# A change to a kernel

A Trainium2 kernel in Tile for eight cores. Each change is traced through the code before it is run; then its result is given, and at the end why.

## The inputs

From the reference program:

~~~python
D_MODEL = 1024
BATCH = 1
SEQ = 512
DEPTH = 2
SB_HEADS = 4
SB_HEAD_DIM = 128
SB_WIDTH = SB_HEADS * SB_HEAD_DIM
SB_BLOCK = 128
SSM_D_INNER = 3 * D_MODEL // 2
SSM_HEAD_DIM = 64
SSM_HEADS = SSM_D_INNER // SSM_HEAD_DIM
SSM_GROUPS = 8
SSM_STATE = 128
SSM_CONV = 4
SSM_CHUNK = 128
SSM_CONV_DIM = SSM_D_INNER + 2 * SSM_GROUPS * SSM_STATE
FFN_HIDDEN = 2816
NORM_EPS = 1e-6
DT_MIN = 1e-3
DT_MAX = 1e-1
IN_WIDTH = 3 * SB_WIDTH + SSM_D_INNER + SSM_CONV_DIM + SSM_HEADS + 2 * D_MODEL
IN_SPLITS = (
    SB_WIDTH,
    2 * SB_WIDTH,
    3 * SB_WIDTH,
    3 * SB_WIDTH + SSM_D_INNER,
    3 * SB_WIDTH + SSM_D_INNER + SSM_CONV_DIM,
    3 * SB_WIDTH + SSM_D_INNER + SSM_CONV_DIM + SSM_HEADS,
    3 * SB_WIDTH + SSM_D_INNER + SSM_CONV_DIM + SSM_HEADS + D_MODEL,
)
kernel_name = "hybrid_stickbreaking_mamba2_macaron"
_drawn_inputs = setup_float32
def setup_float32(seed: int = 0) -> dict:
    key = jax.random.key(0)
    ks = jax.random.split(key, 24)
    def dense(k, shape, fan_in):
        return jax.random.normal(k, shape, jnp.float32) * (fan_in ** -0.5)
    def gain(k, width):
        return 1.0 + 0.02 * jax.random.normal(k, (DEPTH, width), jnp.float32)
    dt = jnp.exp(jax.random.uniform(ks[8], (DEPTH, SSM_HEADS), jnp.float32,
                                    minval=math.log(DT_MIN), maxval=math.log(DT_MAX)))
    dt_bias = dt + jnp.log(-jnp.expm1(-dt))
    a_log = jnp.log(jax.random.uniform(ks[9], (DEPTH, SSM_HEADS), jnp.float32, minval=1.0, maxval=16.0))
    return {
        "x": jax.random.normal(ks[0], (BATCH, SEQ, D_MODEL), jnp.float32),
        "ffn1_norm": gain(ks[1], D_MODEL),
        "ffn1_w_up": dense(ks[2], (DEPTH, D_MODEL, 2 * FFN_HIDDEN), D_MODEL),
        "ffn1_w_down": dense(ks[3], (DEPTH, FFN_HIDDEN, D_MODEL), FFN_HIDDEN),
        "mix_norm": gain(ks[4], D_MODEL),
        "w_in": dense(ks[5], (DEPTH, D_MODEL, IN_WIDTH), D_MODEL),
        "conv_w": dense(ks[6], (DEPTH, SSM_CONV, SSM_CONV_DIM), SSM_CONV),
        "conv_b": 0.02 * jax.random.normal(ks[7], (DEPTH, SSM_CONV_DIM), jnp.float32),
        "dt_bias": dt_bias,
        "a_log": a_log,
        "d_skip": 1.0 + 0.02 * jax.random.normal(ks[10], (DEPTH, SSM_HEADS), jnp.float32),
        "ssm_norm": gain(ks[11], SSM_D_INNER),
        "w_branch_sb": dense(ks[12], (DEPTH, SB_WIDTH, D_MODEL), SB_WIDTH),
        "w_branch_ssm": dense(ks[13], (DEPTH, SSM_D_INNER, D_MODEL), SSM_D_INNER),
        "w_out": dense(ks[14], (DEPTH, D_MODEL, D_MODEL), D_MODEL),
        "ffn2_norm": gain(ks[15], D_MODEL),
        "ffn2_w_up": dense(ks[16], (DEPTH, D_MODEL, 2 * FFN_HIDDEN), D_MODEL),
        "ffn2_w_down": dense(ks[17], (DEPTH, FFN_HIDDEN, D_MODEL), FFN_HIDDEN),
        "final_norm": 1.0 + 0.02 * jax.random.normal(ks[18], (D_MODEL,), jnp.float32),
    }
def setup_float32(seed=0):
    import zlib
    import numpy as np
    out = dict(_drawn_inputs(seed))
    spreads = {}
    factors = {'ffn1_norm': 4.034,
     'conv_b': 2.958,
     'd_skip': 7.104,
     'ssm_norm': 4.299,
     'ffn2_norm': 5.583,
     'final_norm': 2.906}
    for name, (base, spread) in spreads.items():
        noise = np.random.default_rng([zlib.crc32(name.encode()), seed]).standard_normal(out[name].shape)
        drawn = base * np.exp(spread * noise) if base else spread * noise
        out[name] = __import__('jax').numpy.asarray(drawn.astype(out[name].dtype))
    for name, factor in factors.items():
        out[name] = (out[name] * factor).astype(out[name].dtype)
    return out
def setup_inputs():
    return {k: jnp.asarray(v).astype(jnp.bfloat16) for k, v in setup_float32(0).items()}
~~~

## The kernel

This version passes the check below.

~~~python
import ml_dtypes
import numpy as np
from concourse import mybir
import concourse.bass as bass
F32 = mybir.dt.float32
BF = mybir.dt.bfloat16
AF = mybir.ActivationFunctionType
OP = mybir.AluOpType
AX = mybir.AxisListType
ALL = ("core_a", "core_b", "hbm")
G = [list(range(8))]
HALF = 256
DH = 128 ** -0.5
TICK = 1 / 1950.0
HID = (118, 117, 117)
def input_shard_spec():
    return {
        "x": (None, None, ALL),
        "ffn1_norm": (None, ALL),
        "mix_norm": (None, ALL),
        "ffn2_norm": (None, ALL),
        "ffn1_w_down": (None, None, ALL),
        "ffn2_w_down": (None, None, ALL),
        "ssm_norm": (None, ALL),
        "dt_bias": (None, ALL),
        "a_log": (None, ALL),
        "d_skip": (None, ALL),
        "w_branch_sb": (None, None, ALL),
        "w_branch_ssm": (None, None, ALL),
        "final_norm": (ALL,),
        "w_out": (None, None, ALL),
    }
def constants():
    i = np.arange(128)
    ident = np.eye(128, dtype=np.float32)
    tri = (i[None, :] >= i[:, None]).astype(np.float32)
    after = (i[:, None] > i[None, :]).astype(np.float32)
    suf = -(i[:, None] >= i[None, :]).astype(np.float32)
    nt = (1.0 - tri) * -30000.0
    table = np.concatenate([ident, tri, suf, -np.ones((128, 128), np.float32), after, nt, nt, nt], axis=1)
    per_core = np.zeros((8, 128, 130), np.float32)
    for r in range(8):
        s = r % 2
        keep = (i[:, None] < 64 * s + np.arange(64)[None, :]).astype(np.float32)
        per_core[r, :, 0:64] = keep
        per_core[r, :, 64:128] = (1.0 - keep) * -30000.0
        per_core[r, :, 128] = DH * (1 - s)
        per_core[r, :, 129] = DH * s
    return table.astype(ml_dtypes.bfloat16), per_core
def kernel(tc, ins, outs):
    nc = tc.nc
    with (
        nc.allow_low_precision(reason="bf16 operands, float32 accumulation"),
        tc.sbuf_pool(name="cst", bufs=1) as cst,
        tc.sbuf_pool(name="wts", bufs=1) as wts,
        tc.sbuf_pool(name="wk", bufs=2) as wk,
        tc.psum_pool(name="ps", bufs=8) as psp,
    ):
        Kernel(tc, nc, ins, outs, cst, wts, wk, psp).run()
def flat(ap):
    return ap.rearrange("p a b -> p (a b)")
class Kernel:
    def __init__(self, tc, nc, ins, outs, cst, wts, wk, psp):
        self.tc, self.nc, self.ins, self.outs = tc, nc, ins, outs
        self.cst, self.wts, self.wk, self.psp = cst, wts, wk, psp
        self.sends = [0, 0]
        self.trigger = [None, None]
        self.before = [None, None]
        self.chores = []
        self.last_pool = None
        self.pe = 0.0
        self.loads = []
        self.early = 1000
    def psum(self):
        return self.psp.tile([128, 512], F32, name="ps", tag="ps", bufs=8)
    def t(self, shape, name, dtype=BF, bufs=None):
        if bufs is None:
            return self.wk.tile(shape, dtype, name=name, tag=name)
        return self.wk.tile(shape, dtype, name=name, tag=name, bufs=bufs)
    def mm(self, out, w, x, start, stop):
        n = 1
        for d in out.shape[1:]:
            n *= d
        self.pe += n * TICK
        self.nc.tensor.matmul(out, w, x, start=start, stop=stop)
    def act(self, out, in_, func, **kw):
        self.nc.scalar.activation(out, in_, func, **kw)
    def send(self, pieces, t, extra=False):
        stream = (t, 2 if extra else self.sends[t] % 2)
        if not extra:
            self.sends[t] += 1
            self.before[t] = self.trigger[t]
        with self.tc.collective(replica_groups=G, shared_outs=[d for d, _ in pieces], sems=len(pieces), stream=stream) as cc:
            prior = self.before[t]
            if prior is not None:
                dep = mybir.DependencyInfo(mybir.DependencyClass.NoSync, mybir.DependencyReason.DATA)
                self.tc.add_manual_dep(cc.barrier_signals[0], prior.ins.name, dep, reason="ready once the exchange before the last has landed")
            for sem, (dst, src) in zip(cc.sems, pieces):
                inc = cc.remote_dma_broadcast_einops(dst, src, remote_sem=sem, repeat="R p f -> S p R f")
                self.pool_next(cc.last_trigger)
                cc.wait_inc(sem, inc, acquire=[dst])
            self.trigger[t] = cc.last_trigger
    def pool_next(self, inst):
        if self.last_pool is not None:
            dep = mybir.DependencyInfo(mybir.DependencyClass.NoSync, mybir.DependencyReason.DATA)
            self.tc.add_manual_dep(inst.ins, self.last_pool.ins.name, dep, reason="GpSimd order")
        self.last_pool = inst
    def setup(self):
        nc, ins, cst = self.nc, self.ins, self.cst
        self.pid = nc.partition_id()
        table, per_core = constants()
        tab = nc.inline_tensor(table, name="ctab")
        pc = nc.inline_tensor(per_core, name="cpercore")
        self.xnat = cst.tile([128, 4, 128], BF, name="xnat")
        nc.sync.dma_start(out=self.xnat[:], in_=ins["x"][0].rearrange("(b p) d -> p b d", p=128))
        tb = cst.tile([128, 1024], BF, name="tb")
        nc.scalar.dma_start(out=tb[:, 0:128], in_=tab[:, 0:128])
        gc = cst.tile([128, 1], BF, name="gcol")
        nc.scalar.dma_start(out=gc[:], in_=ins["ffn1_norm"][0].unsqueeze(1))
        self.tab_rest = (tb[:, 128:1024], tab[:, 128:1024])
        self.pc = cst.tile([128, 130], F32, name="pc")
        self.pc_src = pc[bass.ds(self.pid, 1)].rearrange("o p f -> (o p) f")
        self.ones = cst.tile([128, HALF], BF, name="ones")
        nc.vector.memset(self.ones[:], 1.0)
        self.mhalf = cst.tile([128, 2], F32, name="mhalf")
        nc.vector.memset(self.mhalf[:], -0.5)
        self.ident, self.tri, self.suf, self.neg, self.after = (tb[:, 128 * i : 128 * i + 128] for i in range(5))
        self.negtri = tb[:, 640:1024]
        self.x = cst.tile([128, 512], F32, name="xres")
        self.g0 = cst.tile([128, 1], F32, name="g0")
        nc.vector.tensor_copy(self.g0[:], gc[:])
    def setup_late(self):
        nc = self.nc
        pcb = self.cst.tile([128, 128], BF, name="pcb")
        nc.vector.tensor_copy(pcb[:], self.pc[:, 0:128])
        self.keep, self.negmask = pcb[:, 0:64], pcb[:, 64:128]
    def load(self, out, in_):
        dma = self.nc.sync.dma_start(out=out, in_=in_)
        self.loads.append(dma)
        if len(self.loads) > 12:
            dep = mybir.DependencyInfo(mybir.DependencyClass.Sync, mybir.DependencyReason.DATA)
            self.tc.add_manual_dep(dma.ins, self.loads[-4 if len(self.loads) < self.early else -3].ins.name, dep, reason="few weight loads in flight")
    def load_ffn(self, pre, l):
        nc, ins, pid = self.nc, self.ins, self.pid
        wu = self.wts.tile([128, 8, 704], BF, name=f"wu_{pre}{l}", tag="wu", bufs=2)
        w = ins[pre + "_w_up"][l]
        for kk in range(4):
            for h in range(2):
                self.load(
                    out=wu[:, 2 * kk : 2 * kk + 2, 352 * h : 352 * h + 352],
                    in_=w[256 * kk : 256 * kk + 256, bass.ds(pid * 352 + 2816 * h, 352)].rearrange("(k p) c -> p k c", p=128),
                )
        wd = self.wts.tile([128, 8, 3, 128], BF, name=f"wd_{pre}{l}", tag="wd", bufs=2)
        d = ins[pre + "_w_down"][l].rearrange("(r q) c -> q r c", r=8)
        for kk in range(2):
            rr = slice(4 * kk, 4 * kk + 4)
            self.load(out=wd[0:117, rr], in_=d[0:351, rr].rearrange("(p i) r c -> p r i c", i=3))
        self.load(out=wd[117:118, :, 0, :], in_=d[351:352])
        return wu, wd
    def load_mix(self, l):
        nc, ins, pid = self.nc, self.ins, self.pid
        wi = self.wts.tile([128, 8, 1348], BF, name=f"wi{l}", tag="wi", bufs=1)
        w = ins["w_in"][l]
        hd = (pid // 2) * 128
        parts = [
            (256, pid * 192 + 3072, 256), (1088, pid * 3 + 6656, 3),
            (448, pid * 128 + 4608, 128), (576, pid * 128 + 5632, 128),
            (0, hd, 128), (128, hd + 512, 128), (960, hd + 1024, 128),
            (1091, pid * 192 + 1536, 256), (704, pid * 128 + 6680, 128), (832, pid * 128 + 7704, 128),
        ]
        for dst, src, n in parts:
            for kk in range(1 if n == 3 else 2):
                m = 8 if n == 3 else 4
                self.load(
                    out=wi[:, m * kk : m * kk + m, dst : dst + n],
                    in_=w[128 * m * kk : 128 * m * (kk + 1), bass.ds(src, n)].rearrange("(k p) c -> p k c", p=128),
                )
        wsb = self.wts.tile([128, 4, 128], BF, name=f"wsb{l}", tag="wsb")
        self.load(out=wsb[:], in_=ins["w_branch_sb"][l].rearrange("(h p) c -> p h c", p=128))
        wa = self.wts.tile([128, 8, 128], BF, name=f"wa{l}", tag="wa")
        if l == 0:
            self.wb = self.wts.tile([128, 2, 8, 128], BF, name="wb")
            nc.gpsimd.memset(self.wb[:], 0.0)
        wb = self.wb
        v = ins["w_branch_ssm"][l].rearrange("(r c) d -> c r d", c=192)
        for kk in range(2):
            self.load(out=wa[:, 4 * kk : 4 * kk + 4], in_=v[0:128, 4 * kk : 4 * kk + 4])
        self.load(out=wb[0:64, 0], in_=v[128:192])
        self.load(out=wb[64:128, 1], in_=v[128:192])
        wo = self.wts.tile([128, 8, 128], BF, name=f"wo{l}", tag="wo")
        for kk in range(2):
            self.load(out=wo[:, 4 * kk : 4 * kk + 4], in_=ins["w_out"][l, 512 * kk : 512 * kk + 512, :].rearrange("(k p) c -> p k c", p=128))
        return wi, wsb, wa, wb, wo
    def load_rows(self):
        nc, ins, pid = self.nc, self.ins, self.pid
        nc.sync.dma_start(out=self.tab_rest[0], in_=self.tab_rest[1])
        nc.sync.dma_start(out=self.pc[:], in_=self.pc_src)
        P = self.cst.tile([19, 512], BF, name="P")
        nc.vector.memset(P[:], 0.0)
        for i, n in enumerate(("ffn1_norm", "mix_norm", "ffn2_norm")):
            src = ins[n][:, :]
            nc.sync.dma_start(out=P[12 + 2 * i : 14 + 2 * i, 0:128], in_=src)
        nc.sync.dma_start(out=P[18:19, 0:128], in_=ins["final_norm"][:].unsqueeze(0))
        cw = ins["conv_w"][:, :, :].rearrange("l k c -> (l k) c")
        for lo, n, src in ((0, 8, cw), (8, 2, ins["conv_b"][:, :])):
            nc.gpsimd.dma_start(out=P[lo : lo + n, 0:192], in_=src[:, bass.ds(pid * 192, 192)])
            nc.gpsimd.dma_start(
                out=P[lo : lo + n, 256:512].rearrange("k (a c) -> k a c", a=2),
                in_=src[:, 1536:3584].rearrange("k (a c) -> k a c", a=2)[:, :, bass.ds(pid * 128, 128)],
            )
        nc.sync.dma_start(out=P[10:12, 0:192], in_=ins["ssm_norm"][:, :])
        row = self.cst.tile([128, 18], BF, name="row")
        for i, n in enumerate(("dt_bias", "a_log", "d_skip")):
            nc.sync.dma_start(out=row[:, 6 * i : 6 * i + 6], in_=ins[n][:, :].rearrange("l h -> (l h)").unsqueeze(0).to_broadcast([128, 6]))
        self.P, self.row = P, row
    def params(self):
        nc, P = self.nc, self.P
        ps = self.psum()
        for c in range(4):
            self.mm(ps[:, 19 * c : 19 * c + 19], P[:, 128 * c : 128 * c + 128], self.ident[0:19, 0:19], True, True)
        self.par = self.cst.tile([128, 4, 19], F32, name="par")
        nc.vector.tensor_copy(self.par[:], ps[:, 0:76].rearrange("p (a b) -> p a b", a=4))
        self.gain = [[self.par[:, 0, 12 + 2 * i + l : 13 + 2 * i + l] for i in range(3)] for l in range(2)]
        self.fn = self.par[:, 0, 18:19]
        self.parh = self.cst.tile([128, 4, 19], F32, name="parh")
        nc.vector.tensor_scalar(self.parh[:], self.par[:], 0.5, None, op0=OP.mult)
        n2 = self.cst.tile([128, 2], F32, name="norm2")
        for c in range(2):
            nc.vector.tensor_copy(n2[64 * c : 64 * c + 64, :], self.parh[0:64, 1, 10:12])
        self.norm2 = [n2[:, l : l + 1] for l in range(2)]
    def params_late(self):
        nc, row = self.nc, self.row
        self.setup_late()
        self.bc = self.cst.tile([128, 18], F32, name="bc")
        nc.vector.tensor_copy(self.bc[:], row[:])
        self.na = self.cst.tile([128, 6], F32, name="na")
        self.act(self.na[:], self.bc[:, 6:12], AF.Exp)
        nc.vector.tensor_scalar(self.na[:], self.na[:], -1.0, None, op0=OP.mult)
    def diag(self, out, cols, n):
        for k in range(n):
            self.chores.append(lambda k=k: self.act(out[:, k, :], self.ident, AF.Copy, scale=cols[:, k : k + 1]))
    def mix_taps(self, l):
        nc = self.nc
        dg = self.cst.tile([128, 4, 5, 128], BF, name=f"dg{l}")
        for c in range(4):
            self.diag(dg[:, c, 0:4, :], self.parh[:, c, 4 * l : 4 * l + 4], 4)
        self.diag(dg[:, :, 4, :], self.parh[:, :, 8 + l], 4)
        return dict(dg=dg, l=l, norm=self.parh[:, :, 10 + l : 11 + l])
    def mix_params(self, l, p):
        dI = self.cst.tile([128, 3, 128], BF, name=f"dI{l}")
        self.diag(dI[:], self.bc[:, 12 + 3 * l : 15 + 3 * l], 3)
        p.update(dtb=self.bc[:, 3 * l : 3 * l + 3], na=self.na[:, 3 * l : 3 * l + 3], dI=dI)
    def send_x(self, t, gain):
        nc = self.nc
        xs = self.x[:, HALF * t : HALF * t + HALF]
        m = self.t([128, 258], "xmsg")
        sq = self.t([128, HALF], "xsq")
        self.act(sq[:], xs, AF.Square)
        nc.vector.tensor_scalar(m[:, 0:HALF], xs, gain, None, op0=OP.mult)
        yield 0.9, 0
        ps = self.psum()
        for c in range(2):
            self.mm(ps[:, c : c + 1], sq[:, 128 * c : 128 * c + 128], self.ones[:, 0:1], True, True)
        self.act(m[:, 256:258], ps[:, 0:2], AF.Copy)
        g = self.t([128, 8, 258], "xg")
        self.send([(g[:], m[:])], t)
        return g
    def send_last(self, t, parts):
        nc = self.nc
        gs = []
        for c, (xb, sq) in enumerate(parts):
            m = self.t([128, 130], "lmsg")
            ps = self.psum()
            self.mm(ps[:, 0:128], xb[:], self.ident, True, True)
            self.mm(ps[:, 128:129], sq[:], self.ones[:, 0:1], True, True)
            nc.vector.tensor_copy(m[:, 0:129], ps[:, 0:129])
            g = self.t([128, 8, HALF], "hg", bufs=6)
            self.send([(g[:, :, 0:129], m[:, 0:129])], t, extra=c == 1)
            gs.append(g)
        yield 12.0 if t == 0 else 3.0
        for c, g in enumerate(gs):
            s = self.t([128, 2], "lsum", F32)
            nc.vector.tensor_reduce(s[:, 0:1], g[:, :, 128:129].rearrange("p r b -> p b r"), AX.X, OP.add)
            r = self.rsqrt(s[:, 0:1], 1.0 / 1024, "rs_l", 1)
            o = self.t([128, 8, 128], "oo")
            nc.vector.tensor_scalar(o[:, 0:6], g[:, 0:6, 0:128], r[:], None, op0=OP.mult)
            self.act(o[:, 6:8], g[:, 6:8, 0:128], AF.Copy, scale=r[:])
            lo = HALF * t + 128 * c
            (nc.sync, nc.scalar)[c].dma_start(out=self.outs[0][0, lo : lo + 128, :], in_=flat(o[:]))
    def norm_scale(self, g):
        nc = self.nc
        s = self.t([128, 2], "ssum", F32)
        nc.vector.tensor_reduce(s[:], g[:, :, 256:258].rearrange("p r b -> p b r"), AX.X, OP.add)
        return self.rsqrt(s[:], 1.0 / 1024, "rs_x")
    def rsqrt(self, s, scale, name, n=2):
        e = self.t([128, n], name + "e", F32)
        self.nc.vector.tensor_scalar(e[:], s, scale, 1e-6, op0=OP.mult, op1=OP.add)
        r = self.t([128, n], name, F32)
        self.pool_next(self.nc.gpsimd.tensor_tensor(r[:], e[:], self.mhalf[:, 0:n], op=OP.pow))
        return r
    def norm_diag(self, r):
        dgn = self.t([128, 2, 128], "dgn")
        for c in range(2):
            self.nc.vector.tensor_scalar(dgn[:, c, :], self.ident, r[:, c : c + 1], None, op0=OP.mult)
        return dgn
    def norm_row(self, dgn):
        ps = self.psum()
        for c in range(2):
            self.mm(ps[:, 128 * c : 128 * c + 128], self.ones[:, 0:128], dgn[:, c, :], True, True)
        rb = self.t([128, 1, HALF], "rb")
        self.act(rb[:, 0, :], ps[:, 0:HALF], AF.Copy)
        return rb
    def ffn(self, t, g, wu, wd, early=False, last=False):
        nc = self.nc
        r = self.norm_scale(g)
        dgn = self.norm_diag(r)
        h = self.t([128, 3, HALF], "hid")
        def gate(n, ps):
            gu = self.t([128, 2, HALF], "gu")
            nc.vector.tensor_tensor(gu[:n], ps[:n].rearrange("p (a b) -> p a b", a=2), rb[:n].to_broadcast([n, 2, HALF]), op=OP.mult)
            th = self.t([128, HALF], "silu")
            self.act(th[:n], gu[:n, 0, :], AF.Tanh, scale=0.5)
            return gu, th
        def product(i, n, gu, th):
            nc.vector.scalar_tensor_tensor(th[:n], th[:n], 1.0, gu[:n, 0, :], op0=OP.add, op1=OP.mult)
            nc.vector.tensor_tensor(h[:n, i, :], gu[:n, 1, :], th[:n], op=OP.mult)
        hg = [self.t([128, 8, HALF], "hg", bufs=6) for _ in range(3)]
        pss = []
        for i, n in enumerate(HID):
            ps = self.psum()
            pss.append(ps)
            for j in range(2):
                for k in range(8):
                    self.mm(ps[:n, HALF * j : HALF * j + HALF], wu[:, k, 352 * j + i : 352 * j + 352 : 3], g[:, k, 0:HALF], k == 0, k == 7)
                if (i, j) == ((0, 1) if early else (1, 0)):
                    rb = self.norm_row(dgn)
                    e0 = gate(HID[0], pss[0])
                if i == 2 and j == 0:
                    self.send([(hg[k][: HID[k]], h[: HID[k], k, :]) for k in range(2)], t)
                if j == 0:
                    yield 0.0
            if i == 1:
                e1 = gate(n, pss[1])
                product(0, HID[0], *e0)
                product(1, n, *e1)
            elif i == 2:
                product(2, n, *gate(n, pss[2]))
                yield 1.8, 0
                self.send([(hg[2][:n], h[:n, 2, :])], t, extra=True)
            if i < 2:
                yield 0.0
        if last:
            pq = [self.psum() for _ in range(2)]
        else:
            ps = self.psum()
        for i, n in enumerate(HID):
            yield (0.6, 0.0, 1.6)[i], 0
            if last and i == 2:
                break
            for c in range(2 if last else 0):
                for k in range(8):
                    self.mm(pq[c][:, 0:128], wd[:n, k, i, :], hg[i][:n, k, 128 * c : 128 * c + 128], i == 0 and k == 0, False)
            if last:
                continue
            for k in range(8):
                self.mm(ps[:, 0:HALF], wd[:n, k, i, :], hg[i][:n, k, :], i == 0 and k == 0, i == 2 and k == 7)
        if not last:
            self.add_x(t, ps[:, 0:HALF], 0.25)
            return
        parts = []
        for c in range(2):
            cs = slice(128 * c, 128 * c + 128)
            for k in range(8):
                self.mm(pq[c][:, 0:128], wd[: HID[2], k, 2, :], hg[2][: HID[2], k, cs], False, k == 7)
            xs = self.x[:, HALF * t + 128 * c : HALF * t + 128 * c + 128]
            nc.vector.scalar_tensor_tensor(xs, pq[c][:, 0:128], 0.25, xs, op0=OP.mult, op1=OP.add)
            xb = self.t([128, 128], "xsb")
            nc.vector.tensor_scalar(xb[:], xs, self.fn, None, op0=OP.mult)
            sq = self.t([128, 128], "lsq")
            self.act(sq[:], xs, AF.Square)
            parts.append((xb, sq))
        yield 0.7, 0
        yield from self.send_last(t, parts)
    def add_x(self, t, ps, scale):
        xs = self.x[:, HALF * t : HALF * t + HALF]
        self.nc.vector.scalar_tensor_tensor(xs, ps, scale, xs, op0=OP.mult, op1=OP.add)
    def mix_state(self, l):
        nc = self.nc
        raw = self.wk.tile([128, 4, 515], BF, name="raw", tag="raw", bufs=2)
        nc.gpsimd.memset(raw[:, :, 0:3], 0.0)
        qk = self.wk.tile([128, 2, 512], BF, name="qk", tag="qk", bufs=2)
        vn = self.wk.tile([128, 4, 128], BF, name="vn", tag="vn", bufs=2)
        return dict(raw=raw, qk=qk, vn=vn, st=None, sb=None, kv=False, end=False)
    def mixer(self, t, g, W, p, S):
        nc = self.nc
        wi = W[0]
        T0 = HALF * t
        r = self.norm_scale(g)
        dgn = self.norm_diag(r)
        def proj(ps, c0):
            for k in range(8):
                self.mm(ps, wi[:, k, c0 : c0 + 128], g[:, k, 0:HALF], k == 0, k == 7)
        def pair(c0, c1):
            ps = self.psum()
            proj(ps[:, 0:256], c0)
            yield 0.0
            proj(ps[:, 256:512], c1)
            return ps
        def scaled(dst, ps):
            nc.vector.tensor_tensor(dst, ps[:].rearrange("p (a b) -> p a b", a=2), rb[:].to_broadcast([128, 2, HALF]), op=OP.mult)
        raw = S["raw"]
        first = yield from pair(448, 576)
        yield 0.0
        ps = self.psum()
        proj(ps[:, 0:256], 256)
        rb = self.norm_row(dgn)
        scaled(raw[:, 2:4, 3 + T0 : 3 + T0 + HALF], first)
        yield 0.0
        proj(ps[:, 256:512], 384)
        scaled(raw[:, 0:2, 3 + T0 : 3 + T0 + HALF], ps)
        yield 0.0
        ps = yield from pair(0, 128)
        qk = S["qk"]
        scaled(qk[:, :, T0 : T0 + HALF], ps)
        q = self.t([128, 2, 64], "q")
        qv = qk[:, 0, T0 : T0 + HALF].rearrange("p (b i) -> p b i", b=2)
        nc.vector.tensor_scalar(q[:], qv[:, :, 0:64], self.pc[:, 128:129], None, op0=OP.mult)
        nc.vector.scalar_tensor_tensor(q[:], qv[:, :, 64:128], self.pc[:, 129:130], q[:], op0=OP.mult, op1=OP.add)
        yield 0.0
        dtr = self.t([128, 2, 3], "dtr", F32)
        zn = self.t([128, 2, 192], "zn")
        for c in range(2):
            ps = self.psum()
            for k in range(8):
                self.mm(ps[:, 0:323], g[:, k, 128 * c : 128 * c + 128], wi[:, k, 960:1283], k == 0, k == 7)
            rc = r[:, c : c + 1]
            nc.vector.scalar_tensor_tensor(dtr[:, c, :], ps[:, 128:131], rc, p["dtb"], op0=OP.mult, op1=OP.add)
            self.act(zn[:, c, :], ps[:, 131:323], AF.Copy, scale=rc)
            self.act(S["vn"][:, 2 * t + c, :], ps[:, 0:128], AF.Copy, scale=rc)
            if c == 0:
                yield 0.0
        sz = self.t([128, 2, 192], "sz")
        self.act(sz[:], zn[:], AF.Tanh, scale=0.5)
        nc.vector.scalar_tensor_tensor(sz[:], sz[:], 1.0, zn[:], op0=OP.add, op1=OP.mult)
        yield 0.0
        msg = self.t([128, 384], "ymsg")
        amsg = self.t([128, 128], "amsg")
        at = self.attention(t, q, S, amsg)
        dt = self.t([128, 2, 3], "dt", F32)
        self.act(dt[:], dtr[:], AF.Softplus)
        next(at)
        dA = self.t([128, 2, 3], "dA")
        nc.vector.tensor_tensor(dA[:], dt[:], p["na"].unsqueeze(1).to_broadcast([128, 2, 3]), op=OP.mult)
        yield 0.0
        S["kv"] = S["kv"] or t == 0
        while not S["kv"]:
            yield None
        xc = self.t([128, 4, HALF], "xc")
        def conv(i0):
            ps = self.psum()
            for i in range(i0, i0 + 2):
                o = ps[:, HALF * (i - i0) : HALF * (i - i0) + HALF]
                for k in range(4):
                    self.mm(o, p["dg"][:, i, k, :], raw[:, i, T0 + k : T0 + k + HALF], k == 0, False)
                self.mm(o, p["dg"][:, i, 4, :], self.ones[:], False, True)
            th = self.t([128, 512], "convth")
            self.act(th[:], ps[:], AF.Tanh)
            nc.vector.scalar_tensor_tensor(flat(xc[:, i0 : i0 + 2, :]), th[:], 1.0, ps[:], op0=OP.add, op1=OP.mult)
        conv(2)
        yield 0.0
        conv(0)
        yield 0.0, 0
        cps = self.psum()
        for i, m in enumerate((self.tri, self.neg, self.after)):
            self.mm(cps[:, 6 * i : 6 * i + 6], m, flat(dA[:]), True, True)
        nb = self.t([128, 2, 3], "ncum", F32)
        nc.vector.tensor_scalar(nb[:], cps[:, 0:6].rearrange("p (c h) -> p c h", c=2), -1.0, None, op0=OP.mult)
        ee = self.t([128, 3, 2, 3], "eend", F32)
        e18 = ee[:].rearrange("p k c h -> p (k c h)")
        self.act(e18[:, 0:6], cps[:, 0:6], AF.Exp)
        self.act(e18[:, 6:12], cps[:, 6:12], AF.Exp, scale=-1.0)
        self.act(e18[:, 12:18], cps[:, 12:18], AF.Exp)
        dec = self.t([128, 2, 3, 128], "dec")
        cps2 = []
        for c in range(2):
            cp = self.psum()
            cps2.append(cp)
            self.mm(cp[:, 0:384], self.ident, self.negtri, True, False)
            for h in range(3):
                self.mm(cp[:, 128 * h : 128 * h + 128], dA[:, c, h : h + 1].to_broadcast([128, 128]), self.tri, False, h == 2)
        yield 1.0, 0
        xp = self.psum()
        for c in range(2):
            cs = slice(128 * c, 128 * c + 128)
            self.mm(xp[:, 192 * c : 192 * c + 128], xc[:, 0, cs], self.ident, True, True)
            self.mm(xp[:, 192 * c + 128 : 192 * c + 192], xc[:, 1, cs], self.ident[:, 0:64], True, True)
        xb = self.t([128, 2, 3, 64], "xnat2")
        nc.vector.tensor_copy(xb[:].rearrange("p c h d -> p (c h d)"), xp[:, 0:384])
        bp = self.psum()
        cb = self.psum()
        for c in range(2):
            cs = slice(128 * c, 128 * c + 128)
            self.mm(bp[:, 128 * c : 128 * c + 128], xc[:, 2, cs], self.ident, True, True)
        for c in range(2):
            cs = slice(128 * c, 128 * c + 128)
            self.mm(cb[:, 128 * c : 128 * c + 128], xc[:, 2, cs], xc[:, 3, cs], True, True)
        bn = self.t([128, 2, 128], "bnat")
        nc.scalar.copy(flat(bn[:]), bp[:, 0:256])
        dte = self.t([128, 2, 3], "dte", F32)
        nc.vector.tensor_tensor(dte[:], dt[:], ee[:, 2], op=OP.mult)
        xe = self.t([128, 2, 3, 64], "xdte")
        nc.vector.tensor_tensor(xe[:], xb[:], dte[:].unsqueeze(3).to_broadcast([128, 2, 3, 64]), op=OP.mult)
        for c in range(2):
            for h in range(3):
                self.act(dec[:, c, h, :], cps2[c][:, 128 * h : 128 * h + 128], AF.Exp, bias=nb[:, c, h : h + 1])
        cbs = self.t([128, 2, 128], "cbs")
        nc.scalar.copy(flat(cbs[:]), cb[:, 0:256])
        yield 0.0, 0
        next(at)
        yield (0.6 if t == 0 else 0.2), 0
        while t == 1 and not S["end"]:
            yield None
        sp = self.psum()
        xd = self.t([128, 2, 3, 64], "xdt")
        gg = self.t([128, 2, 3, 128], "gg")
        def weigh():
            nc.vector.tensor_tensor(xd[:], xb[:], dt[:].unsqueeze(3).to_broadcast([128, 2, 3, 64]), op=OP.mult)
            for c in range(2):
                nc.vector.tensor_tensor(gg[:, c], dec[:, c], cbs[:, c, :].unsqueeze(1).to_broadcast([128, 3, 128]), op=OP.mult)
        states = [S["sb"]]
        for c in range(2 - t):
            self.mm(sp[:, 192 * c : 192 * c + 192], bn[:, c, :], xe[:, c].rearrange("p h d -> p (h d)"), True, True)
            st = self.t([128, 3, 64], "state", F32, bufs=4)
            spv = sp[:, 192 * c : 192 * c + 192].rearrange("p (h d) -> p h d", h=3)
            if S["st"] is None:
                nc.vector.tensor_copy(st[:], spv)
            else:
                for h in range(3):
                    nc.vector.scalar_tensor_tensor(st[:, h, :], S["st"][:, h, :], ee[:, 1, c, h : h + 1], spv[:, h, :], op0=OP.mult, op1=OP.add)
            sb = self.t([128, 3, 64], "stateb", bufs=4)
            nc.vector.tensor_copy(sb[:], st[:])
            S["st"], S["sb"] = st, sb
            states.append(sb)
            if c == 0:
                weigh()
        S["end"] = True
        yield 1.4, 0
        ip = self.psum()
        yi = self.t([128, 2, 3, 64], "yinter")
        c0 = 1 if states[0] is None else 0
        for c in range(c0, 2):
            self.mm(ip[:, 192 * c : 192 * c + 192], xc[:, 3, 128 * c : 128 * c + 128], flat(states[c][:]), True, True)
        nc.vector.tensor_tensor(
            yi[:, c0:], ip[:, 192 * c0 : 384].rearrange("p (c h d) -> p c h d", h=3, d=64),
            ee[:, 0, c0:].unsqueeze(3).to_broadcast([128, 2 - c0, 3, 64]), op=OP.mult,
        )
        yp = self.psum()
        for c in range(2):
            for h in range(3):
                o = yp[:, 192 * c + 64 * h : 192 * c + 64 * h + 64]
                self.mm(o, p["dI"][:, h, :], xb[:, c, h, :], True, False)
                self.mm(o, gg[:, c, h, :], xd[:, c, h, :], False, True)
        y1 = self.t([128, 2, 192], "y1")
        if c0:
            nc.vector.tensor_copy(y1[:, 0], yp[:, 0:192])
        nc.vector.tensor_tensor(flat(y1[:, c0:]), yp[:, 192 * c0 : 384], yi[:, c0:].rearrange("p c h d -> p (c h d)"), op=OP.add)
        y2 = self.t([128, 2, 192], "y2")
        nc.vector.tensor_tensor(y2[:], y1[:], sz[:], op=OP.mult)
        sq = self.t([128, 2, 192], "ysq")
        ms = self.t([128, 2], "yms", F32)
        for c in range(2):
            self.act(sq[:, c], y2[:, c], AF.Square, accum_out=ms[:, c : c + 1])
        yield 0.9, 0
        r2 = self.rsqrt(ms[:], 0.25 / 192, "rs_y")
        dgy = self.norm_diag(r2)
        next(at)
        ya = self.t([128, 8, 128], "ya")
        self.send([(ya[:], amsg[:])], t)
        yield 0.0
        ps = yield from pair(704, 832)
        gs = self.t([128, 2, HALF], "gu")
        scaled(gs[:], ps)
        gt = self.t([128, 512], "gate")
        self.act(gt[:], flat(gs[:]), AF.Tanh, scale=0.5)
        yield 0.8, 0
        next(at)
        yt = self.psum()
        for c in range(2):
            self.mm(yt[:, 128 * c : 128 * c + 128], y2[:, c, 0:128], dgy[:, c, :], True, True)
            self.mm(yt[64 * c : 64 * c + 64, 256:384], y2[:, c, 128:192], dgy[:, c, :], True, True)
        nc.vector.tensor_scalar(msg[:, 0:256], yt[:, 0:256], p["norm"][:, 0], None, op0=OP.mult)
        nc.vector.tensor_scalar(msg[:, 256:384], yt[:, 256:384], self.norm2[p["l"]], None, op0=OP.mult)
        y = self.t([128, 8, 384], "yg")
        yield 0.7, 0
        self.send([(y[:], msg[:])], t, extra=True)
        yield from self.mix_out(t, y, ya, gt, W)
    def attention(self, t, q, S, msg):
        nc = self.nc
        nj = 2 * t + 2
        col, cols = {}, 0
        for j in range(nj):
            b0 = max(j - 2 * t, 0)
            for b in range(b0, 2):
                col[j, b] = cols
                cols += 64
        qk, vn = S["qk"], S["vn"]
        def scores(ps, j, stop):
            b0 = max(j - 2 * t, 0)
            self.mm(ps[:, col[j, b0] : col[j, b0] + 64 * (2 - b0)], qk[:, 1, 128 * j : 128 * j + 128], flat(q[:, b0:2, :]), True, stop)
        zp = self.psum()
        for j in range(nj):
            scores(zp, j, True)
        lk = self.t([128, 448], "at_lk")
        self.act(lk[:, :cols], zp[:, :cols], AF.Softplus)
        for b in range(2):
            d = col[2 * t + b, b]
            nc.vector.tensor_tensor(lk[:, d : d + 64], lk[:, d : d + 64], self.keep, op=OP.mult)
        yield
        tp = self.psum()
        for j in range(nj):
            b0 = max(j - 2 * t, 0)
            scores(tp, j, False)
            if j >= 2 * t:
                c = col[j, b0]
                self.mm(tp[:, c : c + 64], self.ident, self.negmask, False, False)
            for jj in range(j, nj):
                c0 = max(jj - 2 * t, 0)
                w = 64 * (2 - c0)
                self.mm(tp[:, col[j, c0] : col[j, c0] + w], self.suf if jj == j else self.neg, lk[:, col[jj, c0] : col[jj, c0] + w], False, jj == nj - 1)
        w = self.t([128, 448], "at_w")
        self.act(w[:, :cols], tp[:, :cols], AF.Exp)
        yield
        yp = self.psum()
        for j in range(nj):
            b0 = max(j - 2 * t, 0)
            n = 64 * (2 - b0)
            self.mm(yp[:, 64 * b0 : 128], vn[:, j, :], w[:, col[j, b0] : col[j, b0] + n], j == 0, j == nj - 1)
        nc.scalar.copy(msg[:], yp[:, 0:128])
        yield
        yield
    def mix_out(self, t, y, ya, gt, W):
        nc = self.nc
        _, wsb, wa, wb, wo = W
        yield 1.0, 0
        pa = self.psum()
        pv = pa[:, 0:256].rearrange("p (b s i) -> p b s i", b=2, s=2)
        for s in range(2):
            for h in range(4):
                self.mm(pv[:, :, s, :], wsb[:, h, :], ya[:, 2 * h + s, :].rearrange("p (b i) -> p b i", b=2), h == 0, h == 3)
        m1 = self.t([128, HALF], "m1")
        nc.vector.scalar_tensor_tensor(m1[:], gt[:, 0:256], 1.0, pa[:, 0:256], op0=OP.add, op1=OP.mult)
        yield 3.4, 0
        pb = self.psum()
        for r in range(8):
            self.mm(pb[:, 0:256], wa[:, r, :], y[:, r, 0:256], r == 0, False)
        for r in range(8):
            for c in range(2):
                self.mm(pb[:, 128 * c : 128 * c + 128], wb[:, c, r, :], y[:, r, 256:384], False, r == 7 and c == 1)
        m2 = self.t([128, HALF], "m2", F32, bufs=1)
        nc.vector.scalar_tensor_tensor(m2[:], gt[:, 256:512], 1.0, pb[:, 0:256], op0=OP.add, op1=OP.mult)
        m = self.t([128, HALF], "mmsg")
        nc.vector.tensor_tensor(m[:], m1[:], m2[:], op=OP.add)
        r = self.t([128, 8, HALF], "hg", bufs=6)
        yield 0.9, 0
        self.send([(r[:], m[:])], t)
        yield 3.1, 0
        ps = self.psum()
        for k in range(8):
            self.mm(ps[:, 0:HALF], wo[:, k, :], r[:, k, :], k == 0, k == 7)
        self.add_x(t, ps[:, 0:HALF], 0.5)
    def stream(self, t):
        nc = self.nc
        ps = self.psum()
        for c in range(2):
            self.mm(ps[:, 128 * c : 128 * c + 128], self.xnat[:, 2 * t + c, :], self.ident, True, True)
        nc.vector.tensor_copy(self.x[:, HALF * t : HALF * t + HALF], ps[:, 0:HALF])
        g = yield from self.send_x(t, self.g0[:])
        yield 3.0
        if t == 1:
            self.params()
            self.W["p", 0] = self.mix_taps(0)
        for l in range(2):
            if l:
                yield 3.0
            yield from self.ffn(t, g, *self.W["ffn1", l], early=(t, l) == (0, 0))
            g = yield from self.send_x(t, self.gain[l][1])
            yield 3.0
            if t == 0:
                if l == 0:
                    self.params_late()
                self.mix_params(l, self.W["p", l])
                self.W["S", l] = self.mix_state(l)
            else:
                while ("S", l) not in self.W:
                    yield None
            yield from self.mixer(t, g, self.W["mix", l], self.W["p", l], self.W["S", l])
            if t == 1 and l == 0:
                self.W["p", 1] = self.mix_taps(1)
                self.W["mix", 1] = self.load_mix(1)
                self.W["ffn2", 1] = self.load_ffn("ffn2", 1)
            g = yield from self.send_x(t, self.gain[l][2])
            yield 3.0
            yield from self.ffn(t, g, *self.W["ffn2", l], early=True, last=l == 1)
            if l == 0:
                g = yield from self.send_x(t, self.gain[1][0])
    def run(self):
        nc = self.nc
        self.setup()
        W = self.W = {}
        W["ffn1", 0] = self.load_ffn("ffn1", 0)
        self.load_rows()
        W["mix", 0] = self.load_mix(0)
        self.early = len(self.loads)
        W["ffn2", 0] = self.load_ffn("ffn2", 0)
        W["ffn1", 1] = self.load_ffn("ffn1", 1)
        E = mybir.EngineType
        with self.tc.manual_schedule(engines={E.PE, E.Activation, E.DVE}):
            gens = {t: self.stream(t) for t in range(2)}
            ready = {0: 0.0, 1: 0.0}
            now = 0.0
            last = 0
            level = {0: 2, 1: 2}
            while gens:
                t = min(gens, key=lambda i: (max(ready[i], now), level[i], i != last, i))
                last = t
                start = max(ready[t], now)
                self.pe = 0.0
                try:
                    lat = next(gens[t])
                except StopIteration:
                    del gens[t]
                    continue
                lat, level[t] = lat if isinstance(lat, tuple) else (lat, 2)
                if lat is None:
                    other = 1 - t
                    ready[t] = max(ready[other], now) + 0.01
                    continue
                for chore in self.chores[:2]:
                    chore()
                del self.chores[:2]
                now = start + self.pe
                fr = gens[t]
                while getattr(fr, 'gi_yieldfrom', None) is not None:
                    fr = fr.gi_yieldfrom
                print('SEG', t, round(start,2), round(now,2), lat, fr.gi_code.co_name, fr.gi_frame.f_lineno, nc.next_id() if hasattr(nc,'next_id') else '', file=__import__('sys').stderr)
                ready[t] = now + lat
~~~

## The check

Each version is built for the chip and then run in the instruction-level simulator with its race detector on. The run must end, and the outputs must be finite and agree with the reference within bounds. A version can fail by a data race, a semaphore race, a deadlock, NaN or inf, wrong values, a read of memory that it has not written, or a refusal by the build. The simulator fills memory that was never written with NaN and refuses most reads of bytes that still belong to an earlier tile. Tile gives a tile its slot at its first write; tiles of one tag take their slots in the order in which the code first writes them, while other ready work may be reordered; a deadlock over slots is found when the kernel is built.

## Change 1, to the kernel above

~~~diff
--- before.py
+++ after.py
@@ -278,15 +278,17 @@
             self.send([(g[:, :, 0:129], m[:, 0:129])], t, extra=c == 1)
             gs.append(g)
         yield 12.0 if t == 0 else 3.0
-        for c, g in enumerate(gs):
+        rs = []
+        for g in gs:
             s = self.t([128, 2], "lsum", F32)
             nc.vector.tensor_reduce(s[:, 0:1], g[:, :, 128:129].rearrange("p r b -> p b r"), AX.X, OP.add)
-            r = self.rsqrt(s[:, 0:1], 1.0 / 1024, "rs_l", 1)
+            rs.append(self.rsqrt(s[:, 0:1], 1.0 / 1024, "rs_l", 1))
+        for c, (g, r) in enumerate(zip(gs, rs)):
             o = self.t([128, 8, 128], "oo")
             nc.vector.tensor_scalar(o[:, 0:6], g[:, 0:6, 0:128], r[:], None, op0=OP.mult)
             self.act(o[:, 6:8], g[:, 6:8, 0:128], AF.Copy, scale=r[:])
             lo = HALF * t + 128 * c
-            (nc.sync, nc.scalar)[c].dma_start(out=self.outs[0][0, lo : lo + 128, :], in_=flat(o[:]))
+            nc.sync.dma_start(out=self.outs[0][0, lo : lo + 128, :], in_=flat(o[:]))
     def norm_scale(self, g):
         nc = self.nc
         s = self.t([128, 2], "ssum", F32)
@@ -335,14 +337,19 @@
                 if (i, j) == ((0, 1) if early else (1, 0)):
                     rb = self.norm_row(dgn)
                     e0 = gate(HID[0], pss[0])
-                if i == 2 and j == 0:
+                    if early:
+                        product(0, HID[0], *e0)
+                if (i, j) == (2, 0) and not early:
                     self.send([(hg[k][: HID[k]], h[: HID[k], k, :]) for k in range(2)], t)
                 if j == 0:
                     yield 0.0
             if i == 1:
                 e1 = gate(n, pss[1])
-                product(0, HID[0], *e0)
+                if not early:
+                    product(0, HID[0], *e0)
                 product(1, n, *e1)
+                if early:
+                    self.send([(hg[k][: HID[k]], h[: HID[k], k, :]) for k in range(2)], t)
             elif i == 2:
                 product(2, n, *gate(n, pss[2]))
                 yield 1.8, 0
~~~

### Trace

1. Hunks in order.
 - `send_last`: the single loop over `gs` becomes two. The first does reduce and rsqrt for both chunks into `rs`; the second does scaling and store. Tags: `lsum`, `rs_le`, `rs_l`, `oo`, all in `wk` with bufs=2. Reads `hg` tiles.
 - `send_last`: the second store moves from `nc.scalar` to `nc.sync`.
 - `ffn`: with `early`, `product(0, ...)` moves to right after `gate(HID[0], pss[0])` at (0,1). Tags `gu`, `silu`, `hid`.
 - `ffn`: with `early`, the two-piece send moves from (2,0) to the end of i == 1. It touches `hg` slots, the sems of stream `(t, sends % 2)`, and the GpSimd chain.
 - With `early` False, both keep their old places.

2. First loop of `send_last`, by hand.
 - c=0: `lsum` slot 0 gets column 0:1 from `g[:, :, 128:129]`; `rs_le` slot 0 and `rs_l` slot 0 follow.
 - c=1: the same in slots 1. Then `zip(gs, rs)` uses r0, then r1.
 - Is a third tile of any tag needed while two live? Both `rs_l` tiles must live until the second loop, and bufs is 2, so they exactly fit.
 - The other stream also allocates two, but no `yield` stands between `rs = []` and the last `dma_start`. All of one stream's uses are therefore emitted before the other stream's first write, and the slots are released by instructions already ahead in the DVE and ScalarE order. No cycle.

3. Unwritten bytes in the same place? `s` is [128, 2] but only column 0:1 is written, and only `s[:, 0:1]` is passed on. With n=1, `e` and `r` are [128, 1], fully written; `self.mhalf[:, 0:1]` was memset in `setup`. The `g` reads are 0:128 and 128:129, inside the 0:129 landed by `self.send([(g[:, :, 0:129], m[:, 0:129])], ...)`. Every byte has a writer.

4. The DVE now takes reduce 0, e0, reduce 1, e1, then the scaling of o0. Reduce 1 waits for the extra exchange before o0 is made. Could that exchange depend on o0 or its store? Its trigger comes from `self.send(..., extra=c == 1)` before the yield, and its source `m` is made from `xb` and `sq`. Nothing in it reads `oo`. On GpSimd, `pool_next` puts rsqrt 0 then rsqrt 1 after both sends, which agrees with the data. This costs at most waiting time.

5. Two stores on `nc.sync`.
 - The rows are `lo = 256 t + 128 c`: 0, 128, 256, 384, disjoint blocks of 128. A missing order between the DMAs therefore does not matter; the Trainium skill on DMA says that two DMAs on one queue are not ordered in completion, and nothing here relies on that.
 - `oo` is written fully: 0:6 by DVE, 6:8 by ScalarE. Tile tracks the store as reader, so the other stream's reuse of the slot waits for it.
 - On the sync queue, all weight loads that either stream needs were emitted before these stores: the last is `self.load_ffn("ffn2", 1)`, consumed by the very ffn that ends in `send_last`. No load waits behind a store that needs it.

6. `product(0, ...)` at (0,1) when `early`.
 - The inserted `if early:` stands inside the `(i, j)` branch, so it runs once, not for every j. With early the branch fires at i=0, j=1, after the k loop of j=1.
 - Thus ps columns 0:256 and 256:512 both carry finished groups (`k == 7` stop) when `gate` reads `ps[:n]`. `rb` is assigned a line before. `e0` is (gu, th) with n = 118.
 - `product` writes `th[:118]` and `h[:118, 0, :]`; all operands start at partition 0, in SBUF, on DVE. Start quadrants agree, so the held-instruction hang condition does not arise.
 - Is it done twice? At i=1 the old call is under `if not early`. Once per path.

7. Slots of `gu` and `silu`, two each. The early order is gu0, th0, product 0, (yield), gu1, th1, product 1, then gu2, th2, product 2. Formerly gu0 stayed live across the yield; now its last reader is emitted within its own segment. In the mixer, `gs` also takes a `gu`; its last reader, the `gate` Tanh, is emitted before that segment's yield. Liveness only shrinks. DVE now waits at product 0 for ScalarE's Tanh, emitted just before it and needing only gu0; no loop.

8. The moved send, early path.
 - At the end of i=1 the lines are `product(1, n, *e1)` and then `self.send([(hg[k][: HID[k]], h[: HID[k], k, :]) for k in range(2)], t)`.
 - Sources: `h[:118, 0]` was written at i=0, `h[:117, 1]` one line earlier. Both precede the send, so Tile sees true read-after-write. Had `product(0)` stayed unmoved this would still hold.
 - Product 2 later writes `h[:117, 2]`, different columns from the pieces in flight.
 - At (2,0) the condition `and not early` prevents a second send. With early False, it fires at (2,0) as before. Exactly one two-piece send per ffn, so `self.sends[t]` keeps its parity.

9. Semaphores: does the sequence within one t change? Before: main (two sems) on `(t, parity)`, then extra on `(t, 2)`. After: the same sequence, with nothing of stream t between the old and new places. `before[t]` and `trigger[t]` are kept per t, so each barrier signal depends on the same prior trigger as earlier. No wait gets a different set of increments. All cores run one program, so the order also agrees across cores.

10. Does the interleaving move? The segment choice depends on `self.pe` and yielded latencies; the hunks add no matmul and no yield. `mm` totals per segment stay, so the segment sequence is unchanged. The send shifts from just after the yield to just before it. On GpSimd, another stream's rsqrt or send may now follow this send instead of preceding it. Does this send need anything emitted later? It needs product 1, and the remote barriers need each core's `hg` slot to be free.

11. `hg` has six slots, two allocated one segment earlier.
 - Peak: one ffn holds 3, freed by the down matmuls; `mix_out` holds 1; `send_last` holds 2. Within one stream these come strictly after each other: `r` is read by the `wo` matmuls before `add_x` and `send_x`, and `pq` matmuls read all three before `send_last`.
 - So each stream holds at most 3, two streams at most 6.
 - End case: t=0 holds 2 through its 12.0, t=1 holds 3 and then 2. That is at most 5.
 - A request always finds a slot whose readers were emitted earlier, so no wait runs against the PE order.

12. Weighing. No new PSUM tile, shape or operand kind appears. SBUF tags and sizes are unchanged. The riskiest new access is the early send reading `h[: HID[0], 0, :]` and `h[: HID[1], 1, :]` before i=2; it is closed by `product(0, HID[0], *e0)` at (0,1) and `product(1, n, *e1)` directly above the send. The next is the pair of live `rs_l` tiles, closed by two bufs and no yield. The forecast is a pass, with a small remainder for the changed GpSimd order of collectives across the two streams.

Verdict before the run: it passes the check (chance of passing: 90 in 100).

### Result

The version passed the check.

## Why change 1 passed

A near version read memory that it had not written, or went out of bounds:

~~~text
concourse.bass_interp.WorkerFailure: Worker process crashed during simulation: 1 (exit code 1), 2 (exit code 1), 3 (exit code 1), 4 (exit code 1), 5 (exit code 1), 6 (exit code 1), 7 (exit code 1), 8 (exit code 1)
Worker 1 raised RuntimeError: Attempt to read data for sbuf tensor hid_266 (id: 37) accessed memory that's uninitialized
(The other workers' errors are in this exception's `raised`, and on stderr.)
~~~

From that version to this one:

~~~diff
--- before.py
+++ after.py
@@ -279,13 +279,15 @@
             gs.append(g)
         yield 12.0 if t == 0 else 3.0
-        for c, g in enumerate(gs):
+        rs = []
+        for g in gs:
             s = self.t([128, 2], "lsum", F32)
             nc.vector.tensor_reduce(s[:, 0:1], g[:, :, 128:129].rearrange("p r b -> p b r"), AX.X, OP.add)
-            r = self.rsqrt(s[:, 0:1], 1.0 / 1024, "rs_l", 1)
+            rs.append(self.rsqrt(s[:, 0:1], 1.0 / 1024, "rs_l", 1))
+        for c, (g, r) in enumerate(zip(gs, rs)):
             o = self.t([128, 8, 128], "oo")
             nc.vector.tensor_scalar(o[:, 0:6], g[:, 0:6, 0:128], r[:], None, op0=OP.mult)
             self.act(o[:, 6:8], g[:, 6:8, 0:128], AF.Copy, scale=r[:])
             lo = HALF * t + 128 * c
-            (nc.sync, nc.scalar)[c].dma_start(out=self.outs[0][0, lo : lo + 128, :], in_=flat(o[:]))
+            nc.sync.dma_start(out=self.outs[0][0, lo : lo + 128, :], in_=flat(o[:]))
     def norm_scale(self, g):
         nc = self.nc
@@ -338,5 +340,5 @@
                     if early:
                         product(0, HID[0], *e0)
-                if (i, j) == ((1, 1) if early else (2, 0)):
+                if (i, j) == (2, 0) and not early:
                     self.send([(hg[k][: HID[k]], h[: HID[k], k, :]) for k in range(2)], t)
                 if j == 0:
@@ -347,4 +349,6 @@
                     product(0, HID[0], *e0)
                 product(1, n, *e1)
+                if early:
+                    self.send([(hg[k][: HID[k]], h[: HID[k], k, :]) for k in range(2)], t)
             elif i == 2:
                 product(2, n, *gate(n, pss[2]))
~~~

The place most easily broken is the early send of `h[: HID[k], k, :]` for k = 0 and 1. Both pieces must be written before the line that sends them. In this version, with `early`, `product(0, HID[0], *e0)` runs at (0,1) and `product(1, n, *e1)` stands directly above the send in the `i == 1` branch, so `h[:118, 0]` and `h[:117, 1]` have writers first.

The near version placed the send under `if (i, j) == ((1, 1) if early else (2, 0))`, inside the j loop. At (1,1) that line comes before `e1 = gate(n, pss[1])` and `product(1, n, *e1)`, so piece k = 1 of `h` had no writer yet. All eight workers crashed, and the one error printed, worker 1's, names `hid_266` as read while uninitialized; `hid` is the tag of `h`. The message does not name the reading instruction, but only the sends read `h`: piece 0 was already written there and piece 2 is sent after `product(2, n, *gate(n, pss[2]))`, so it is the send of piece 1.

The rule comes from the code and the message: Tile derives a read's dependency from writes traced before it, and a later write cannot feed an earlier send. The `send_last` hunk also holds: both `rs_l` tiles fit their two buffers, and the two stores cover disjoint rows.

On a chip. No chip run of this version is shown, and a pass in the simulator leaves that open.

The trace in hindsight. The forecast was right, and step 8 decided it by finding both products ahead of the send. Step 8 also says "Had `product(0)` stayed unmoved this would still hold", which is true: `product(0)` would then run in the `i == 1` branch, still above the send.

Step 9's "nothing of stream t between the old and new places" holds for sends only, and step 10's "from just after the yield" is false: the old send came after that yield and also after the eight matmuls of (2, 0). The order of the sends within a stream is unchanged, so the conclusion stands. Step 2 is also inexact in naming only the DVE and ScalarE order: the `rs_le` slots are released by GpSimd's `pow`, which `pool_next` keeps in order.

Step 10's doubt over moved GpSimd order and step 12's remainder are settled for the simulator by the pass. Step 11's slot count, at most 3 per stream and 6 in all, recounts correctly.

To carry over. When a send is moved earlier in an unrolled loop, check for each piece that the line writing it is traced above the new place, including whether the new place is inside the inner loop or after it.
